# A change to a kernel

A Trainium2 kernel in raw Bass. Each change is traced through the code before it is run; then its result is given, and at the end why.

## The inputs

From the reference program:

~~~python
D_MODEL = 2048
BATCH = 1
SEQ = 256
DEPTH = 1
N_MEM = 256
NORM_EPS = 1e-6
NEG_INF = -1e30
A_HEADS = 12
A_KV_HEADS = 4
A_HEAD_DIM = 64
A_WIDTH = A_HEADS * A_HEAD_DIM
A_KV_WIDTH = A_KV_HEADS * A_HEAD_DIM
WINDOW = 128
BLOCK = 128
ROPE_THETA = 10000.0
R_HEADS = 12
R_HEAD_DIM = 64
R_WIDTH = R_HEADS * R_HEAD_DIM
DECAY_LORA = 64
ICLR_LORA = 64
N_DIR = 2
GN_EPS = 64e-5
R_SHIFT_WIDTH = 3 * R_WIDTH + N_DIR * DECAY_LORA + N_DIR * ICLR_LORA
X_HEADS = 4
X_HEAD_DIM = 128
X_WIDTH = X_HEADS * X_HEAD_DIM
N_BRANCH = 3
IN_WIDTH = (2 * A_WIDTH + 2 * A_KV_WIDTH + R_SHIFT_WIDTH + R_WIDTH
            + 2 * X_WIDTH + N_BRANCH * D_MODEL)
_first_inputs = first_inputs
_narrow_inputs = first_inputs
N_META = 16
POOL_WIDTH = D_MODEL
POOL_WINDOWS = (2, 4, 8, 16)
POOL_GROUPS = len(POOL_WINDOWS)
POOL_GROUP_DIM = POOL_WIDTH // POOL_GROUPS
LRU_WIDTH = D_MODEL
LRU_HEAD_DIM = 256
LRU_HEADS = LRU_WIDTH // LRU_HEAD_DIM
CONV_WIDTH = 4
LRU_C = 8.0
D_FF = 4 * D_MODEL
def setup_inputs(seed=0):
    out = dict(first_inputs(seed))
    for name, value in second_inputs(seed + 1).items():
        if name != "x":
            out[name + "_2"] = value
    for name, value in third_inputs(seed + 2).items():
        if name != "x":
            out[name + "_3"] = value
    return out
def setup_inputs(seed=0):
    import zlib
    import numpy as np
    out = dict(_drawn_inputs(seed))
    spreads = {}
    factors = {'meta_tokens_2': 8.0,
     'norm1_g_2': 8.0,
     'w_in_2': 3.139,
     'pool_w_2': 3.396,
     'pool_scale_2': 8.0,
     'conv_w_2': 64.0,
     'conv_b_2': 64.0,
     'gate_a_w_2': 64.0,
     'gate_a_b_2': 64.0,
     'gate_x_w_2': 64.0,
     'gate_x_b_2': 64.0,
     'lru_lambda_2': 64.0,
     'w_out_2': 3.13,
     'norm2_g_2': 64.0,
     'ln1_b_3': 2.698}
    for name, (base, spread) in spreads.items():
        noise = np.random.default_rng([zlib.crc32(name.encode()), seed]).standard_normal(out[name].shape)
        drawn = base * np.exp(spread * noise) if base else spread * noise
        out[name] = __import__('jax').numpy.asarray(drawn.astype(out[name].dtype))
    for name, factor in factors.items():
        out[name] = (out[name] * factor).astype(out[name].dtype)
    return out
~~~

## The kernel

This version passes the check below. Parts that the changes do not touch are left out, as marked.

~~~python
import numpy as np
import concourse.bass as bass
from concourse import mybir
from contextlib import ExitStack
P = 128
D = 2048
KT = D // P
T = 256
META = 16
TM = META + T
NB = T // P
HALF = KT // 2
UNIT = HALF * P
RING = 4
A_HEADS, A_KV, HD = 12, 4, 64
A_T = A_HEADS * HD // P
KV_T = A_KV * HD // P
R_HEADS = 12
PAIRS = R_HEADS * HD // P
# ... lines 20 to 22 left out
X_HEADS = 4
X_T = X_HEADS
# ... lines 25 to 43 left out
STREAM = [("plain", 14), ("mem_kv", 8), ("attn", 30), ("rwkv", 24), ("merge_a", 40), ("merge_b", 6), ("wout1", 16),
# ... lines 45 to 48 left out
for _name, _n in STREAM:
    FIRST[_name] = N_TILES
    N_TILES += _n
COUNT = dict(STREAM)
# ... lines 53 to 58 stand in the diff
ATTN_TILES = [("shift", k) for k in range(ATTN_BEFORE)] + [x for unit in ATTN_UNITS for x in unit]
BESIDE = 1 + 3
MERGE_A = 10
GO_START, GO_PREP, GO_GRAM, GO_LEVEL, GO_STEP = 8, 24, 3, 1, 1
SHIFT_TILE = 5
# ... lines 64 to 72 left out
PCOL = {}
N_PARAM = 0
for _name, _n in PARAMS:
    PCOL[_name] = N_PARAM
# ... lines 77 to 85 left out
def constants():
# ... lines 87 to 90 left out
    rot = np.zeros((P, P), f)
# ... lines 92 to 97 left out
    half = HD // 2
    inv = np.float32(10000.0) ** (-np.arange(half, dtype=f) / np.float32(half))
    ang = np.arange(T, dtype=f)[None, :] * inv.astype(f)[:, None]
    cos, sin = (np.tile(fn(ang).astype(f), (4, 1)) for fn in (np.cos, np.sin))
# ... lines 102 to 117 left out
class Steps:
    def __init__(self, sem, names):
        self.sem, self.names = sem, list(names)
        self.place = {n: k for k, n in enumerate(self.names)}
        assert len(self.place) == len(self.names), "a step's name stands twice"
        self.cursor = 0
    def at(self, name, it=None):
        n = self.place[name] + 1
        return n if it is None else it * len(self.names) + n
    def done(self, ins, name):
        assert self.names[self.cursor % len(self.names)] == name, (name, self.names[self.cursor % len(self.names)])
        self.cursor += 1
        ins.then_inc(self.sem, 1)
def need(eng, steps, name, it=None):
    eng.wait_ge(steps.sem, steps.at(name, it))
class Tile:
    def __init__(self, first, t, loops=()):
        self.first, self.t, self.loops = first, t, tuple(loops)
    def sum(self, c, m):
        for reg, per in self.loops:
            c = reg * (per * m) + c
        return c
# ... lines 140 to 163 left out
def build(nc, stream, consts, params, w2, a2, wgu, memT, xT, metaT, out):
    F, R = mybir.dt.float32, mybir.dt.float32r
# ... lines 166 to 168 left out
    with ctx:
        def sem(name):
            return ctx.enter_context(nc.semaphore(name))
        K = 1024
# ... lines 173 to 175 left out
        def at(name, offset, shape, dtype=F):
            size = 4 * int(np.prod(shape[1:]))
            assert offset + size <= slab, (name, offset + size - slab)
            return nc.alloc_sbuf_tensor_at(name, list(shape), dtype, offset=base + offset)
        raw = at("raw", 0, [P, RING, HALF, P])
# ... lines 181 to 183 left out
        par = at("par", 62 * K, [P, N_PARAM])
# ... lines 185 to 188 left out
        hw_sb = at("hw_sb", 72 * K + 384, [P, 24])
        RSTD = 72 * K + 512
        B = 74 * K
        banks = [ctx.enter_context(nc.psum_tensor(f"bank{b}", [P, 512], F)) for b in range(8)]
        def const(name):
            return cst[:, CCOL[name]:CCOL[name] + dict(CONSTS)[name]]
        def col(name, k):
            return par[:, PCOL[name]:PCOL[name] + dict(PARAMS)[name]][:, bass.ds(k, 1)]
        raw_in = [sem(f"raw_in{k}") for k in range(RING)]
        hi_ready, lo_ready, units_used = sem("hi_ready"), sem("lo_ready"), sem("units_used")
        def split_hi(act, tile, units=(0, 1)):
            if not tile.loops and tile.first + tile.t >= N_TILES + PAD:
                return
            for k in units:
                slot = (2 * tile.parity + k) % RING
                g = tile.first + tile.t
                act.wait_ge(raw_in[slot], tile.sum(16 * (g // 2 + 1), 8))
                if not tile.start:
                    act.wait_ge(units_used, tile.units(k + 1 - RING))
                nc.scalar.activation(w_hi[:, slot], raw[:, slot], ACT.Copy).then_inc(hi_ready, 1)
# ... lines 209 to 218 left out
        def product(dst, moving, slot, j, kt, first, last, n=T):
# ... lines 220 to 235 left out
        def plain_phase(pe, phase, moving, bank_free, n=T, before=None, entry=None, after=None, peel=1):
            def body(tile):
                if tile.loops or tile.t >= 2:
                    pe.wait_ge(bank_free, tile.local(1, -1))
                elif entry is not None:
                    entry(tile.t)
                first = not tile.loops and tile.t == 0
                full_tile(pe, tile, moving, n, before if first else None)
                hooked(tile, after)
            run_tiles(pe, phase, 2, body, peel=peel)
# ... lines 246 to 251 left out
        class Norm:
            def __init__(self, name, src, n, g, dst, scratch, rstd=RSTD):
# ... lines 254 to 257 left out
                self.hi, self.lo, self.sums, self.stat, self.rooted, self.known = (
                    sem(f"{name}_{b}") for b in ("hi", "lo", "sums", "stat", "rooted", "known"))
            def act_tile(self, act, kt):
                nc.scalar.activation(self.dst[:, kt, 0], self.src[:, kt], ACT.Identity, scale=col(self.g, kt)).then_inc(self.hi, 1)
# ... lines 262 to 267 left out
            def pool_tile(self, pool, kt):
                pool.wait_ge(self.sums, kt * 2 + 1)
                nc.gpsimd.tensor_tensor(self.sq[:], self.src[:, kt], self.src[:, kt], ALU.mult).then_inc(self.sums, 1)
                pool.wait_ge(self.sums, kt * 2 + 2)
                nc.gpsimd.tensor_tensor(self.acc[:], self.acc[:], self.sq[:], ALU.add).then_inc(self.sums, 1)
            def pool(self, pool, src_ready, before=0):
                pool.wait_ge(src_ready, before + 1)
                self.pool_start(pool)
                with pool.Fori(0, KT) as kt:
                    pool.wait_ge(src_ready, kt + (before + 1))
                    self.pool_tile(pool, kt)
            def pe(self, pe):
                pe.wait_ge(self.sums, 2 * KT + 1)
                nc.tensor.matmul(banks[2][:, 0:self.n], const("ones"), self.acc[:], start=True, stop=True).then_inc(self.stat, 1)
            def act_root(self, act):
                act.wait_ge(self.stat, 1)
                nc.scalar.activation(self.std[:], banks[2][:, 0:self.n], ACT.Sqrt, bias=EPS, scale=1.0 / D).then_inc(self.rooted, 1)
            def dve_rstd(self, v):
                v.wait_ge(self.rooted, 1)
                nc.vector.reciprocal(self.rstd[:], self.std[:]).then_inc(self.known, 1)
                v.wait_ge(self.known, 1)
            def ready(self, pe, k):
                pe.wait_ge(self.lo, HALF * (k + 1))
        hx = at("hx", B, [P, KT, 2, T], R)
        sg = at("sg", B + 32 * K, [P, KT, T])
        pl = at("pl", B + 48 * K, [P, 14, T])
        rkv = at("rkv", B + 62 * K, [P, 20, T])
        mkv = at("mkv", B + 82 * K, [P, 8, T])
        Z = B + 90 * K
# ... lines 297 to 299 left out
        x_norm = Norm("x_norm", x_raw, T, "norm_g", hx, B + 122 * K)
        mem_norm = Norm("mem_norm", mem_raw, T, "mem_norm_g", mem_hl, B + 126 * K, B + 129 * K)
        mem_out, plain_out = (sem(n) for n in ("mem_out", "plain_out"))
        def dve_scaled_phase(v, phase, norm, dst, out_sem, hooks=None, late=None, peel=1):
            rstd = norm.rstd[:, norm.n - T:]
            def body(tile):
                hooked(tile, hooks)
                tile_done(v, tile)
                nc.vector.tensor_tensor(dst[:, tile.local()], banks[tile.parity][:, 0:T], rstd, ALU.mult).then_inc(out_sem, 1)
                split_lo(v, tile.later())
                hooked(tile, late)
            run_tiles(v, phase, 2, body, peel=peel)
        def dve_pre_phase(v, phase, norm, tmp, pre_sem, out_sem, hooks=None):
# ... lines 313 to 328 left out
        def act_split_phase(act, phase, hooks=None, peel=1):
            def body(tile):
                split_hi(act, tile.later())
                hooked(tile, hooks)
            run_tiles(act, phase, 2, body, peel=0 if hooks is None else peel)
# ... lines 334 to 336 left out
        pads_zero, shift_copied, shift_step, agate_pre, agate_out = (
            sem(n) for n in ("pads_zero", "shift_copied", "shift_step", "agate_pre", "agate_out"))
# ... lines 339 to 341 left out
        def act_beside(act, tiles):
            for k in tiles:
                tile, kind, m, n = beside(k)
                split_hi(act, tile.later(), (0,))
                if kind == "silu":
                    act.wait_ge(agate_pre, n + 1)
                    nc.scalar.activation(sg[:, m], sa[:, n % 2], ACT.Silu).then_inc(agate_out, 1)
                split_hi(act, tile.later(), (1,))
        def dve_beside(v, tiles):
            for k in tiles:
# ... lines 352 to 354 left out
                if kind == "silu":
                    if n >= 2:
                        v.wait_ge(agate_out, n - 1)
                    nc.vector.tensor_tensor(sa[:, n % 2], psum, x_norm.rstd[:], ALU.mult).then_inc(agate_pre, 1)
# ... lines 359 to 365 left out
                nc.vector.tensor_tensor(p[:, 1:T + 1], psum, x_norm.rstd[:], ALU.mult).then_inc(shift_copied, 1)
                v.wait_ge(shift_copied, n + 1)
                nc.vector.tensor_tensor(s[:], p[:, 0:T], p[:, 2:T + 2], ALU.add).then_inc(shift_step, 1)
                v.wait_ge(shift_step, 3 * n + 1)
                nc.vector.scalar_tensor_tensor(s[:], s[:], 0.5, p[:, 1:T + 1], ALU.mult, ALU.subtract).then_inc(shift_step, 1)
                v.wait_ge(shift_step, 3 * n + 2)
                nc.vector.scalar_tensor_tensor(rkv[:, m], s[:], col("mu", m), p[:, 1:T + 1], ALU.mult, ALU.add).then_inc(shift_step, 1)
                split_lo(v, tile.later())
        def pe_beside(pe, tiles):
            for k in tiles:
                tile = beside(k)[0]
                if k < 2:
                    pe.wait_ge(mem_out, COUNT["mem_kv"] - 1 + k)
                else:
                    _, kind, _, n = beside(k - 2)
                    pe.wait_ge(agate_pre if kind == "silu" else shift_copied, n + 1)
                full_tile(pe, tile, hx)
        def unit_tiles(u):
            first = ATTN_BEFORE + sum(len(x) for x in ATTN_UNITS[:u])
# ... lines 385 to 391 stand in the diff
        sc = [at(f"sc{b}", Z + 4 * K * b, [P, 4, T]) for b in range(2)]
        pr = [at(f"pr{b}", Z + 8 * K + 4 * K * b, [P, 4, T]) for b in range(2)]
        pt = [at(f"pt{b}", Z + 16 * K + 4 * K * b, [P, 4, T]) for b in range(2)]
        mx = at("mx", Z + 24 * K, [P, 10, 4])
# ... lines 396 to 401 left out
        def exp_names(u):
            return [f"ex{u}"] * (u < len(U_ALL)) + [f"sk{u}"] * (u < A_T)
        at_a = Steps(sem("attn_act"), ["sq0"] + [f"std{b}" for b in range(4)] + ["sq1", "std4", "std5", "sq2", "std6", "std7", "vt", "vm0", "vm1"]
# ... lines 405 to 418 stand in the diff
                     + ["sc0"] + [n for u in U_ALL for n in (f"sc{u + 1}", f"tr{u}", f"pv{u}") if n != f"sc{len(U_ALL)}"])
        def heads(u):
            return [(HD * h, HD, b) for h in range(2) for b in range(NB)] if u < A_T else [(0, P, b) for b in range(NB)]
        def sc_bank(u, h):
            return banks[2 + h] if u < A_T else banks[2 + u % 2]
        def pt_bank(u, h):
            return banks[4 + h] if u < A_T else banks[4 + u % 2]
# ... lines 426 to 432 stand in the diff
                tiles = pl[:, 0:8] if k == 0 else pl[:, 8:12]
            else:
                act.wait_ge(mem_out, X_T)
                tiles = mkv[:, 0:X_T]
            at_a.done(nc.scalar.activation(sq_at[:, (0, 8, 12)[k]:(8, 12, 16)[k]], tiles, ACT.Square), f"sq{k}")
        def pe_stats(pe, which):
            for b in which:
                need(pe, at_a, "sq0" if b < 4 else "sq1" if b < 6 else "sq2")
                if b >= 5:
                    need(pe, at_a, f"std{b - 5}")
                at_p.done(nc.tensor.matmul(banks[STAT_BANK[b]][:], const("bdones" if b < 4 else "ones"), sq_at[:, 2 * b:2 * b + 2],
                                           start=True, stop=True), f"stat{b}")
        def act_roots(act, which):
            for b in which:
                need(act, at_p, f"stat{b}")
                dim = HD if b < 4 else P
                at_a.done(nc.scalar.activation(rs_at[:, 2 * b:2 * b + 2], banks[STAT_BANK[b]][:].rearrange("p (a t) -> p a t", a=2),
                                               ACT.Sqrt, bias=EPS, scale=1.0 / dim), f"std{b}")
        def dve_factors(v, which):
            for b in which:
                need(v, at_a, f"std{b}")
                at_v.done(nc.vector.reciprocal(rs_at[:, 2 * b:2 * b + 2], rs_at[:, 2 * b:2 * b + 2]), f"rstd{b}")
        def dve_normed(v, first, last, name):
            need(v, at_v, f"rstd{last // 2 - 1}")
            for k, ((buf, c), g) in list(enumerate(zip(at_src, at_g)))[first:last]:
                ins = nc.vector.scalar_tensor_tensor(buf[:, c], buf[:, c], col(g, 0), rs_at[:, k], ALU.mult, ALU.mult)
# ... lines 459 to 472 stand in the diff
                    need(act, at_p, f"tr{u - 2}")
                for n in range(len(heads(u))):
                    src = sc[u % 2][:, n] if u < A_T else sc_bank(u, 0)[:, T * n:T * n + T]
                    last = nc.scalar.activation(pr[u % 2][:, n], src, ACT.Exp, bias=ngm[:, u, n:n + 1],
                                                scale=1.0 if u < A_T else P ** -0.5, accum_out=sm[:, u, n:n + 1])
                at_a.done(last, f"ex{u}")
                if u < A_T:
# ... lines 480 to 503 stand in the diff
                    last = nc.tensor.transpose(banks[VT_BANK][:, o:o + P], pl[:, 12 + c, b * P:b * P + P], const("ident"))
# ... lines 505 to 517 stand in the diff
                if u >= 2:
                    w = u - 1 if u < A_T or u == A_T else u - 2
                    if w < A_T:
                        need(pe, at_v, f"mask{w}")
# ... lines 522 to 525 left out
                for r, n, b in heads(u):
                    q = pl[r:r + n, u if u < A_T else 8 + u - A_T, b * P:b * P + P]
                    k = pl[r:r + n, A_T + u // 3, :] if u < A_T else mkv[:, u - A_T, :]
                    last = nc.tensor.matmul(sc_bank(u, r // HD)[:, b * T:b * T + T], q, k, start=True, stop=True)
# ... lines 530 to 535 stand in the diff
                    need(pe, at_a, f"pt{u - 1}")
                for n, (r, _, b) in enumerate(heads(u)):
                    for kb in range(NB):
                        o = kb * T + b * P
                        last = nc.tensor.transpose(pt_bank(u, r // HD)[:, o:o + P], pr[u % 2][:, n, kb * P:kb * P + P], const("ident"))
                at_p.done(last, f"tr{u}")
                pe_beside(pe, others[:1])
# ... lines 543 to 548 stand in the diff
                        c = (2 * (u // 3) + h) * HD if u < A_T else (u - A_T) * P
                        v = (vtok if u < A_T else vmtok)[:, kb, c:c + rows]
                        last = nc.tensor.matmul(pv_bank(u)[h * HD:h * HD + rows, 0:T], v, pt[u % 2][:, 2 * h + kb],
                                                start=kb == 0, stop=kb == NB - 1)
# ... lines 553 to 575 stand in the diff
                    need(v, at_p, f"sc{u}")
                    if u >= 2:
                        need(v, at_a, f"ex{u - 2}")
                    mask = const("amask").rearrange("p (b k) -> p b k", b=NB)
# ... lines 580 to 599 left out
            def scale(u):
# ... lines 601 to 612 left out
                first, second, *others = unit_tiles(u)
                dve_beside(v, [first, second])
                need(v, at_p, f"pv{u}")
                v.wait_ge(agate_out, u + 1)
# ... lines 617 to 627 stand in the diff
                scale(u)
        kkn = at("kkn", B + 54 * K, [P, PAIRS, T])
        yall = kkn[:].rearrange("p a (c i) -> p a c i", c=NCH)
        v_bd = at("v_bd", B + 128 * K, [P, NCH, P])
# ... lines 632 to 647 left out
            w["ml"] = v_bd if d == 0 else at("ml1", o + 19 * K, [P, NCH, P])
            for k, n in enumerate(("s", "sx", "ad", "bb", "kd", "e1", "e2", "e3", "th")):
                w[n] = at(f"{n}_{d}", o + 8 * K + K * k, [P, T])
            dirs.append(w)
# ... lines 652 to 695 stand in the diff
            nc.gpsimd.memset(v_bd[:], 0.0).then_inc(zeroed, 1)
            for d in range(2):
                for m in (dirs[d]["abd"], dirs[d]["rbd"], dirs[d]["bbd"], dirs[d]["kbd"]):
                    nc.gpsimd.memset(m[:], 0.0).then_inc(zeroed, 1)
# ... lines 700 to 702 left out
        rw_o = Steps(sem("rwkv_pool"), ["w2t", "a2t", "vbd"] + [f"{n}{d}" for d in D2 for n in ("kbd", "rbd")]
                     + [f"{n}{d}" for d in D2 for n in ("t0_", "t1_", "ml1_")] + [f"{n}{d}" for d in D2 for n in ("u0_", "u1_")]
                     + [f"ml{l}_{d}" for l in LV if l > 1 for d in D2])
        rw_v = Steps(sem("rwkv_dve"), [f"{n}{d}" for d in D2 for n in ("u", "s", "sx")] + [f"{n}{d}" for d in D2 for n in ("ad", "bb", "t", "kd")]
# ... lines 707 to 713 left out
        rw_a = Steps(sem("rwkv_act"), [f"{n}{d}" for d in D2 for n in ("thw", "tha")] + ["vtok0"]
                     + [f"{n}{d}" for d in D2 for n in ("e1", "e2", "e3")] + [f"btok{d}" for d in D2] + [f"ktok{d}" for d in D2]
                     + [f"X{l}_{d}" for l in LV for d in D2] + [f"SA{s}_{d}" for s in ST for d in D2])
        rw_p = Steps(sem("rwkv_pe"), [f"{n}{d}" for d in D2 for n in ("zw", "za")] + ["vtok0"]
# ... lines 718 to 727 left out
        def dve_pair_tile(v, p, j):
# ... lines 729 to 731 left out
            nc.vector.tensor_tensor(dst, banks[tile.parity][:, 0:T], x_norm.rstd[:], ALU.mult).then_inc(gate_kept, 1)
# ... lines 733 to 941 left out
        def pe_rwkv(pe):
            pe.wait_ge(shift_copied, SHIFT_T)
            pe.wait_ge(agate_pre, A_T + X_T)
            with pe.Fori(0, PAIRS) as p:
# ... lines 946 to 950 left out
                def turned(bank, src):
                    for c in range(NCH):
                        last = nc.tensor.transpose(bank[:, P * c:P * c + P], src[:, c], const("ident"))
                    return last
# ... lines 955 to 961 stand in the diff
                    rw_p.done(nc.tensor.matmul(bank_of(d, 0)[:, 0:T], w2t[h], rkv[h, 18], start=True, stop=True), f"zw{d}")
                    rw_p.done(nc.tensor.matmul(bank_of(d, 1)[:, 0:T], a2t[h], rkv[h, 19], start=True, stop=True), f"za{d}")
                need(pe, rw_o, "vbd", p)
# ... lines 965 to 1061 left out
        t2 = at("gn_t2", G0 + 26 * K, [P, PAIRS, T])
        gn_o = Steps(sem("gn_pool"), ["zero"])
        gn_a = Steps(sem("gn_act"), ["gate", "sq", "std"] + [f"hi{q}" for q in range(5)])
        gn_v = Steps(sem("gn_dve"), ["sum", "mean", "center", "var", "rstd", "yn"]
                     + [f"{n}{p}" for p in range(PAIRS) for n in ("ln", "bonus", "sum", "y")]
                     + [f"lo{q}" for q in range(5)])
        gn_p = Steps(sem("gn_pe"), ["bonus0", "bonus1", "bonus2", "y0", "y1", "y2"])
# ... lines 1069 to 1078 left out
        def act_gn(act):
            need(act, rw_v, f"Y{NCH - 1}_1", PAIRS - 1)
            act.wait_ge(gate_kept, BESIDE * PAIRS)
# ... lines 1082 to 1092 left out
            gn_v.done(nc.vector.tensor_reduce(gsum[:], y24, AX.X, ALU.add), "sum")
# ... lines 1094 to 1127 left out
                gn_p.done(nc.tensor.matmul(banks[3 + b][:], const("bdones"), rkv[:, 2 * b:2 * b + 2], start=True, stop=True), f"bonus{b}")
# ... lines 1129 to 1146 left out
        def act_merge(act):
            def body(tile):
# ... lines 1149 to 1152 left out
                if b < N_BRANCH:
# ... lines 1154 to 1157 left out
                    nc.scalar.activation(gt[:, b], gpre[:, b], ACT.Sigmoid,
                                         bias=col("gate_b", rnd(tile, KT * b, 1))).then_inc(gate_out, 1)
# ... lines 1160 to 1176 left out
        def dve_merge(v):
            def body(tile):
# ... lines 1179 to 1182 left out
                if b < N_BRANCH:
                    nc.vector.tensor_tensor(gpre[:, b], banks[tile.parity][:, 0:T], x_norm.rstd[:], ALU.mult).then_inc(gate_pre, 1)
# ... lines 1185 to 1198 left out
        def pe_merge(pe):
            def body(tile):
# ... lines 1201 to 1204 left out
                if b < N_BRANCH:
                    if b < 2 and not tile.loops:
                        pe.wait_ge(gate_kept, BESIDE * PAIRS - 1 + b)
# ... lines 1208 to 1220 left out
        def act_merge_b(act):
            def body(tile):
                act.wait_ge(mg_step, tile.local(5, 5 * MERGE_A - 2))
                for b in range(N_BRANCH):
                    nc.scalar.activation(gt_b[:, b], keep[b][:, tile.local()], ACT.Sigmoid,
                                         bias=col("gate_b", tile.local(1, KT * b + MERGE_A))).then_inc(gate_out, 1)
# ... lines 1227 to 1345 left out
        lru_a = Steps(sem("lru_act"), ["tanh", "exp", "sqrt"])
        lru_v = Steps(sem("lru_dve"), ["one", "scan"])
        lru_o = Steps(sem("lru_pool"), ["ix", "sq", "b", "out"])
# ... lines 1349 to 1387 left out
                lru_o.done(nc.gpsimd.tensor_tensor(mv[:], av[:], av[:], ALU.mult), "sq")
# ... lines 1389 to 1393 left out
        def act_lru(act):
            need_lam(act)
            for tile, g, j, n in own_tiles("lru"):
# ... lines 1397 to 1405 left out
                for o in range(8):
# ... lines 1407 to 1412 left out
                    nc.scalar.activation((gx[g % 2] if ax else ga)[:, k, m], own_bank(tile, o)[:, 0:TM], ACT.Sigmoid,
                                         bias=col("gate_x_b" if ax else "gate_a_b", c)).then_inc(lru_gate, 1)
# ... lines 1415 to 1477 left out
        lam_a = Steps(sem("lam_act"), ["abs", "exp"])
        TERMS = list(range(15, 0, -2))
        lam_v = Steps(sem("lam_dve"), ["two", "inv", "z", "zz", "h15"] + [f"{n}{k}" for k in TERMS[1:] for n in ("m", "h")]
# ... lines 1481 to 1489 left out
        def dve_lam(v):
            e, z, zz, h, t = (lam_sb[:, k] for k in (0, 1, 2, 3, 4))
            def then(ins, name):
                lam_v.done(ins, name)
                need(v, lam_v, name)
            need(v, lam_a, "exp")
            then(nc.vector.tensor_scalar(t, e, 2.0, None, ALU.add), "two")
            then(nc.vector.reciprocal(t, t), "inv")
            then(nc.vector.tensor_tensor(z, e, t, ALU.mult), "z")
            then(nc.vector.tensor_tensor(zz, z, z, ALU.mult), "zz")
            then(nc.vector.tensor_scalar(h, zz, 0.0, 1.0 / TERMS[0], ALU.mult, ALU.add), "h15")
            for k in TERMS[1:]:
                then(nc.vector.tensor_tensor(h, h, zz, ALU.mult), f"m{k}")
                then(nc.vector.tensor_scalar(h, h, 1.0 / k, None, ALU.add), f"h{k}")
            then(nc.vector.scalar_tensor_tensor(h, h, 2.0, z, ALU.mult, ALU.mult), "log")
            then(nc.vector.tensor_scalar(t, par[:, PCOL["lam"]:PCOL["lam"] + KT], -1.0, 0.0, ALU.mult, ALU.max), "neg")
            then(nc.vector.tensor_tensor(t, t, h, ALU.add), "sum")
            then(nc.vector.tensor_scalar(lam_sb[:, 1], t, 8.0, None, ALU.mult), "s8")
            then(nc.vector.tensor_scalar(lam_sb[:, 2], t, -8.0, None, ALU.mult), "n8")
# ... lines 1509 to 1551 left out
        def dve_add_phase(v, phase, dst, scale, out_sem, norm=None):
# ... lines 1553 to 1561 left out
        class Mlp:
# ... lines 1563 to 1600 left out
            def act(self, act, hooks=None, last=None):
                def up(tile, g):
# ... lines 1603 to 1608 left out
                    nc.scalar.activation(self.q[b][:], self.r[b][:], ACT.Square).then_inc(self.sq, 1)
                    act.wait_ge(self.sq, self.nth(tile, 1, g))
# ... lines 1611 to 1619 left out
            def dve(self, v, hooks=None):
                def up(tile, g):
# ... lines 1622 to 1625 left out
                    if not (self.is_group(g, 0) and self.early(tile, g)):
                        v.wait_ge(self.sq, self.nth(tile, -1, g))
# ... lines 1628 to 1646 left out
            def pe(self, pe, before, after=None, entry=None, last=None):
                def up(tile, g):
                    if self.is_group(g, 0) and self.early(tile, g) and entry is not None:
                        entry(tile.t)
                    if not self.early(tile, g):
                        pe.wait_ge(self.relu, self.nth(tile, -1, g))
                    elif not self.is_group(g, 0):
                        pe.wait_ge(self.out, self.nth(tile, -1, g))
                    first = self.is_group(g, 0) and not tile.loops and tile.t == 0
                    full_tile(pe, tile, self.moving, T, before if first else None)
                    if first and after is not None:
                        after()
                def down(tile, g):
                    if self.early(tile, g):
                        pe.wait_ge(self.relu, self.nth(tile, KT - 1, g))
                    else:
                        pe.wait_ge(self.out, self.nth(tile, -1, g))
                    def hidden_ready(k):
                        pe.wait_ge(self.lo, self.nth(tile, HALF * (k + 1) - tile.t, g))
                    full_tile(pe, tile, self.hid, T, hidden_ready if self.early(tile, g) else None)
                    self.last_hooked(tile, g, last)
                self.groups(pe, up, down, SHIFT_TILE // 2 + 2 if last else 1)
# ... lines 1669 to 1763 left out
        g_o = Steps(sem("gla_pool"), ["zero"])
        g_a = Steps(sem("gla_act"), ["csq"] + [f"cstd{b}" for b in range(4)] + [f"idn{h}" for h in H4] + ["abs", "exp", "ln"]
# ... lines 1766 to 1770 left out
        g_v = Steps(sem("gla_dve"), ["crs0", "crs1", "min", "la"] + [f"sum{h}" for h in H4] + ["rest", "crs2", "crs3", "cy", "dec", "qd"]
                    + ["ke", "ki", "clo0", "clo1", "sc0", "sc1"] + state_names(0) + state_names(1) + ["ors0"] + state_names(2) + ["on0", "ors1"]
                    + state_names(3) + ["on1", "oy0", "oy1", "ors2", "on2", "ors3", "olo0", "olo1", "on3", "oy2", "olo2", "oy3", "olo3"])
        g_p = Steps(sem("gla_pe"), [f"cst{b}" for b in range(4)] + [f"z{h}" for h in H4]
# ... lines 1775 to 1789 left out
        def act_gla(act):
# ... lines 1791 to 1844 left out
            after = {1: [conv_roots], 2: [log_sigmoid], 5: [decays], 7: [conv_hi], 9: [keys_by_token],
# ... lines 1846 to 1857 left out
        def dve_gla(v):
# ... lines 1859 to 1930 left out
            after = {1: [lambda: conv_factors([0])], 2: [lambda: conv_factors([1])], 3: [log_sums], 4: [lambda: conv_factors([2])],
# ... lines 1932 to 1949 left out
        def pe_gla(pe):
# ... lines 1951 to 1974 left out
            def values_by_token(which):
                pe.wait_ge(gp_out, 1 + 2 * GLA_H + (4 if which[0] == 0 else GLA_VT))
# ... lines 1977 to 2015 left out
            after = {1: [conv_sums, decay_gates], 9: [keys_by_token], 10: [scores], 13: [lambda: values_by_token((0, 2))],
# ... lines 2017 to 2029 left out
        class LayerNorm:
            def __init__(self, name, x, g, b, dst, scratch):
# ... lines 2032 to 2037 left out
                self.o = Steps(sem(name + "_pool"), ["shifted", "sum", "square", "squares"])
                self.a = Steps(sem(name + "_act"), ["shift", "mu", "std"] + last)
                order = ["musq", "var", "mean", "cen0", "cen1", "rstd", "nrm0", "nrm1", "cen2", "lo0", "nrm2", "lo1", "cen3", "nrm3", "lo2", "lo3"]
                self.v = Steps(sem(name + "_dve"), [n for n in order if dst is not None or not n.startswith("lo")])
                self.p = Steps(sem(name + "_pe"), ["shift", "mean", "var"])
# ... lines 2043 to 2047 left out
            def pool(self, pool, src_ready, before=0):
                pool.wait_ge(src_ready, before + 1)
                for acc in (self.acc, self.acc2):
                    nc.gpsimd.memset(acc[:], 0.0).then_inc(self.quarter, 1)
                with pool.Fori(0, KT // 4) as kt:
                    pool.wait_ge(src_ready, kt + (before + 1))
# ... lines 2054 to 2058 left out
                with pool.Fori(0, KT) as kt:
                    pool.wait_ge(src_ready, kt + (before + 1))
# ... lines 2061 to 2063 left out
                    self.o.done(nc.gpsimd.tensor_tensor(self.acc[:], self.acc[:], self.d[:], ALU.add), "sum")
# ... lines 2065 to 2073 left out
            def pe(self, pe):
                need(pe, self.o, "squares", KT - 1)
                for bank, acc, name in ((2, self.acc, "mean"), (3, self.acc2, "var")):
                    self.p.done(nc.tensor.matmul(banks[bank][:, 0:T], const("ones"), acc[:], start=True, stop=True), name)
# ... lines 2078 to 2124 left out
            def ready(self, pe, k):
                need(pe, self.v, f"lo{2 * k + 1}")
# ... lines 2127 to 2133 left out
        def _(sp):
            for k in range(RING):
                sp.dma_start(raw[:, k], stream[k]).then_inc(raw_in[k], 16)
            rounds = N_UNITS // RING
            by_round = stream[0:RING * rounds].rearrange("(n k) p j c -> n k p j c", k=RING)
            with sp.Fori(1, rounds) as n:
                for k in range(RING):
                    sp.wait_ge(lo_ready, n * RING + (k + 1 - RING))
                    sp.dma_start(raw[:, k], by_round[n, k]).then_inc(raw_in[k], 16)
            for u in range(RING * rounds, N_UNITS):
                sp.wait_ge(lo_ready, u + 1 - RING)
                sp.dma_start(raw[:, u % RING], stream[u]).then_inc(raw_in[u % RING], 16)
# ... lines 2146 to 2169 left out
        def _(act):
            act.dma_start(par[:], params).then_inc(in_par, 16)
# ... lines 2172 to 2186 left out
            act.wait_ge(in_par, 16)
            split_all(x_norm, in_x)
            def after_plain0():
                x_norm.act_root(act)
# ... lines 2191 to 2201 stand in the diff
            act_merge_b(act)
            act.wait_ge(in_meta, 16)
            act_norm_phase(act, "wout1", norm1, wout1_out)
            act_func_phase(act, "gpool", gpl, gpool_pre, PO, ACT.Sigmoid, gpool_out, {0: lambda: norm1.act_root(act)})
# ... lines 2206 to 2218 left out
        def _(v):
# ... lines 2220 to 2222 left out
            for t in range(RING // 2):
                split_lo(v, Tile(0, t))
            v.wait_ge(in_par, 16)
            split_all(x_norm)
# ... lines 2227 to 2237 stand in the diff
            dve_merge_b(v)
            dve_wout1(v)
            dve_pre_phase(v, "gpool", norm1, gpl, gpool_pre, gpool_out, {0: lambda: norm1.dve_rstd(v)})
            dve_pre_phase(v, "gelu", norm1, gel, gelu_pre, gelu_out)
# ... lines 2242 to 2250 left out
            mlp3.dve(v)
            ln2.dve(v)
        @block.tensor
        def _(pe):
# ... lines 2255 to 2267 stand in the diff
            plain_phase(pe, "wout1", mg, wout1_out, before=lambda k: pe.wait_ge(mg_lo, HALF * (k + 1)),
                        entry=lambda t: pe.wait_ge(gate_pre, N_BRANCH * MERGE_A))
            plain_phase(pe, "gpool", u1, gpool_pre, before=lambda k: norm1.ready(pe, k), after={0: lambda: norm1.pe(pe)},
                        entry=lambda t: pe.wait_ge(wout1_out, KT - 1 + t))
            plain_phase(pe, "gelu", u1, gelu_pre, entry=lambda t: pe.wait_ge(gpool_pre, KT - 1 + t))
            pe_pool(pe)
            pe_lru(pe)
            plain_phase(pe, "glru", u1, glru_pre, entry=lambda t: pe.wait_ge(vl_copied, KT))
            plain_phase(pe, "wout2", mg2, wout2_out, before=lambda k: pe.wait_ge(mg2_lo, HALF * (k + 1)),
                        entry=lambda t: pe.wait_ge(glru_pre, KT - 1 + t))
            mlp2.pe(pe, lambda k: norm2.ready(pe, k), lambda: norm2.pe(pe), lambda t: pe.wait_ge(wout2_out, KT - 1 + t))
            pe_conv3(pe)
            pe_gla(pe)
            plain_phase(pe, "wout3", mix, wout3_out, before=lambda k: need(pe, g_v, ("clo1", "olo3")[k]),
                        entry=lambda t: pe.wait_ge(gp_out, COUNT["gla"] - 1 + t),
                        after={SHIFT_TILE: lambda: ln1.pe_shift(pe)}, peel=SHIFT_TILE // 2 + 2)
            ln1.pe(pe)
            mlp3.pe(pe, lambda k: ln1.ready(pe, k), entry=lambda t: pe.wait_ge(wout3_out, KT - 1 + t),
# ... lines 2286 to 2296 left out
    tiles = {"shift": full_tiles(rs), "silu": full_tiles(np.concatenate([by_pairs(ag), rg, xg], 1))}
# ... lines 2298 to 2365 left out
~~~

## The check

Each version is built for the chip and then run in the instruction-level simulator with its race detector on. The run must end, and the outputs must be finite and agree with the reference within bounds. A version can fail by a data race, a semaphore race, a deadlock, NaN or inf, wrong values, a read of memory that it has not written, or a refusal by the build. The simulator fills memory that was never written with NaN and refuses most reads of bytes that still belong to an earlier tile. The race detector takes semaphore waits and drains, with what follows from them, as order. Queue order serves between TensorE's matmuls and transposes, except in the row-tile case below; on another engine it does not order a compute instruction's write after an earlier compute instruction's read, whatever the distance. It also counts as data races, when nothing orders them, two engines on one PSUM bank and 32-partition quadrant, reads included; two matmuls from different row tiles of one tiling mode into one bank and quadrant; and two Pool instructions in which different Q7 cores both read or both write the same 16 partitions, the cores being counted from each operand's start partition. A wait on an engine's compute instruction covers its earlier compute instructions. Most reads of SBUF or PSUM bytes last written under another tensor's name are refused, padding included.

## Change 1, to the kernel above

~~~diff
--- before.py
+++ after.py
@@ -53,6 +53,7 @@
 PAD = RING // 2
 N_UNITS = 2 * (N_TILES + PAD)
 SHIFT_T = 3 * PAIRS + 2
+ATTN_FIRST = 4
 ATTN_BEFORE = 6
 ATTN_UNITS = [[("silu", u if u < A_T else A_T + PAIRS + u - A_T), ("shift", ATTN_BEFORE + u)]
               + ([("shift", ATTN_BEFORE + A_T + X_T + u)] if ATTN_BEFORE + A_T + X_T + u < SHIFT_T else []) for u in range(A_T + X_T)]
@@ -385,7 +386,7 @@
             return list(range(first, first + len(ATTN_UNITS[u])))
         sq_at = at("sq_at", B + 32 * K, [P, 16, T])
         rs_at = sq_at
-        tmp_at = at("tmp_at", Z, [P, 8, T])
+        rope_tmp = [at(f"rope_tmp{b}", B + (122, 130)[b] * K, [P, 2, T]) for b in range(2)]
         vtok = at("vtok", Z + 32 * K, [P, NB, KV_T * P])
         vmtok = at("vmtok", Z + 34 * K, [P, NB, X_T * P])
         U_ALL = range(A_T + X_T)
@@ -405,14 +406,13 @@
                      + exp_names(0) + [n for u in U_ALL for n in exp_names(u + 1) + [f"pt{u}"]])
         def attn_dve_names():
             names = [f"rstd{b}" for b in range(6)] + ["norm"]
-            names += [f"{s}{b}" for b in range(4) for s in ("sin", "cos", "rope")]
+            names += [f"{s}{b}" for b in range(4) for s in ("sin", "cos", "rope")] + ["rstd6", "rstd7", "xnorm"]
             def soft(u):
                 return [f"{s}{u}" for s in (("mask", "max", "msk", "neg", "dsk") if u < A_T else ("max", "neg"))]
             names += soft(0)
             for u in U_ALL:
                 names += soft(u + 1) if u + 1 < len(U_ALL) else []
                 names += ([f"den{u}"] if u < A_T else []) + [f"rd{u}", f"pr{u}", f"y{u}"]
-                names += [["rstd6"], ["rstd7"], ["xnorm"]][u] if u < 3 else []
             return names
         at_v = Steps(sem("attn_dve"), attn_dve_names())
         at_p = Steps(sem("attn_pe"), [f"stat{b}" for b in range(8)] + [f"rot{b}" for b in range(4)] + ["vt", "vm0", "vm1"]
@@ -426,7 +426,7 @@
         def pv_bank(u):
             return banks[6 + u % 2]
         STAT_BANK = [3, 4, 5, 6, 7, 3, 4, 5]
-        VT_BANK, VM_BANK, ROT_BANK = 5, (6, 5), (2, 3, 7, 4)
+        VT_BANK, VM_BANK, ROT_BANK = 5, (6, 5), (2, 3, 7, 6)
         def act_squares(act, k):
             if k < 2:
                 act.wait_ge(plain_out, (8, 12)[k])
@@ -459,14 +459,14 @@
             at_v.done(ins, name)
         def act_attn(act):
             act.wait_ge(mem_out, COUNT["mem_kv"])
-            act_beside(act, (0, 1))
-            act_beside(act, [2])
+            act_beside(act, [0])
             need(act, at_p, "vt")
             at_a.done(nc.scalar.activation(vtok[:], banks[VT_BANK][:].rearrange("p (b c) -> p b c", b=NB), ACT.Copy), "vt")
             for b in range(NB):
                 need(act, at_p, f"vm{b}")
                 at_a.done(nc.scalar.activation(vmtok[:, b], banks[VM_BANK[b]][:], ACT.Copy), f"vm{b}")
-            act_beside(act, range(3, ATTN_BEFORE))
+                act_beside(act, [1 + b])
+            act_beside(act, range(3, ATTN_FIRST))
             def exps(u):
                 need(act, at_v, f"neg{u}")
                 if u >= 2:
@@ -480,24 +480,29 @@
                     need(act, at_v, f"dsk{u}")
                     at_a.done(nc.scalar.activation(es[:, u], es[:, u], ACT.Exp), f"sk{u}")
             exps(0)
+            act_beside(act, range(ATTN_FIRST, ATTN_BEFORE))
             for u in U_ALL:
                 first, *others = unit_tiles(u)
                 if u + 1 < len(U_ALL):
                     exps(u + 1)
                 act_beside(act, [first])
+                act_kk_root(act, u)
                 need(act, at_p, f"tr{u}")
                 for h in range(2 if u < A_T else 1):
                     last = nc.scalar.activation(pt[u % 2][:, 2 * h:2 * h + 2],
                                                 pt_bank(u, h)[:].rearrange("p (b q) -> p b q", b=NB), ACT.Copy)
                 at_a.done(last, f"pt{u}")
                 act_beside(act, others)
+                if u == A_T - 1:
+                    act_kk_squares(act)
+        def pe_rotated(pe):
+            need(pe, at_v, "norm")
+            for b in range(4):
+                at_p.done(nc.tensor.matmul(banks[ROT_BANK[b]][:], const("rot"), pl[:, 2 * b:2 * b + 2], start=True, stop=True), f"rot{b}")
         def pe_attn(pe):
             pe_beside(pe, [0])
-            need(pe, at_v, "norm")
             need(pe, at_a, "std7")
-            for b in range(4):
-                at_p.done(nc.tensor.matmul(banks[ROT_BANK[b]][:], const("rot"), pl[:, 2 * b:2 * b + 2], start=True, stop=True), f"rot{b}")
-            pe_beside(pe, [1])
+            need(pe, at_v, "rope3")
             for b in range(NB):
                 for c in range(KV_T):
                     o = (b * KV_T + c) * P
@@ -505,13 +510,12 @@
             at_p.done(last, "vt")
             for b in range(NB):
                 if b == 1:
-                    pe_beside(pe, [2])
+                    pe_beside(pe, [1])
                     need(pe, at_a, "vt")
                 for c in range(X_T):
                     last = nc.tensor.transpose(banks[VM_BANK[b]][:, c * P:c * P + P], mkv[:, 4 + c, b * P:b * P + P], const("ident"))
                 at_p.done(last, f"vm{b}")
-            pe_beside(pe, range(3, ATTN_BEFORE))
-            need(pe, at_v, "rope3")
+            pe_beside(pe, range(2, ATTN_FIRST))
             def scores(u):
                 if u == A_T:
                     need(pe, at_v, "xnorm")
@@ -530,6 +534,7 @@
                 at_p.done(last, f"sc{u}")
             def values(u):
                 first, *others = unit_tiles(u)
+                pe_kk(pe, u)
                 pe_beside(pe, [first])
                 need(pe, at_v, f"pr{u}")
                 if u >= 1:
@@ -543,6 +548,8 @@
                 need(pe, at_a, f"pt{u}")
                 if u >= 2:
                     need(pe, at_v, f"y{u - 2}")
+                if u in KK_UNITS:
+                    need(pe, kk_a, f"root{KK_UNITS.index(u)}")
                 for h in range(2 if u < A_T else 1):
                     rows = HD if u < A_T else P
                     for kb in range(NB):
@@ -553,23 +560,30 @@
                 at_p.done(last, f"pv{u}")
                 pe_beside(pe, others[1:])
             scores(0)
+            pe_beside(pe, range(ATTN_FIRST, ATTN_BEFORE))
             for u in U_ALL:
                 if u + 1 < len(U_ALL):
                     scores(u + 1)
                 values(u)
-        def dve_attn(v):
-            dve_beside(v, (0, 1))
+        def dve_rope(v, which):
             need(v, at_v, "norm")
-            for b in range(4):
+            for b in which:
                 need(v, at_p, f"rot{b}")
                 cos, sin = (const(n).unsqueeze(1).broadcast_to([P, 2, T]) for n in ("cos", "sin"))
                 two = pl[:, 2 * b:2 * b + 2]
-                t2 = tmp_at[:, 2 * b:2 * b + 2]
+                t2 = rope_tmp[b % 2][:]
+                if b >= 2:
+                    need(v, at_v, f"rope{b - 2}")
                 at_v.done(nc.vector.tensor_tensor(t2, banks[ROT_BANK[b]][:].rearrange("p (a t) -> p a t", a=2), sin, ALU.mult), f"sin{b}")
                 at_v.done(nc.vector.tensor_tensor(two, two, cos, ALU.mult), f"cos{b}")
                 need(v, at_v, f"cos{b}")
                 at_v.done(nc.vector.tensor_tensor(two, two, t2, ALU.add), f"rope{b}")
-            dve_beside(v, range(2, ATTN_BEFORE))
+        def dve_attn(v):
+            dve_beside(v, [0])
+            dve_factors(v, [7])
+            dve_beside(v, [1])
+            dve_normed(v, 8, 16, "xnorm")
+            dve_beside(v, range(2, ATTN_FIRST))
             def soft(u):
                 nb = len(heads(u))
                 if u < A_T:
@@ -617,11 +631,9 @@
                 m = u if u < A_T else 12 + u - A_T
                 at_v.done(nc.vector.tensor_tensor(sg[:, m], pv_bank(u)[:, 0:T], sg[:, m], ALU.mult), f"y{u}")
                 dve_beside(v, others)
-                if u < 2:
-                    dve_factors(v, [6 + u])
-                elif u == 2:
-                    dve_normed(v, 8, 16, "xnorm")
+                dve_kk(v, u)
             soft(0)
+            dve_beside(v, range(ATTN_FIRST, ATTN_BEFORE))
             for u in U_ALL:
                 if u + 1 < len(U_ALL):
                     soft(u + 1)
@@ -652,44 +664,48 @@
         ks = at("ks", B + 82 * K + 17 * K, [P, T])
         keep = [at("gate0", B + 122 * K, [P, PAIRS, T]), at("gate1", B + 48 * K, [P, PAIRS, T]), rkv[:, PAIRS:2 * PAIRS]]
         gate_kept = sem("gate_kept")
-        sq_kk = at("sq_kk", B + 109 * K, [P, PAIRS, T])
-        nrm_kk = at("nrm_kk", B + 90 * K, [P, PAIRS, T])
+        nrm_kk = at("nrm_kk", B + 48 * K, [P, PAIRS, T])
         THIRDS = range(3)
+        KK_UNITS = [A_T + b for b in THIRDS]
         kk_a = Steps(sem("kk_act"), [f"sq{b}" for b in THIRDS] + ["tanh"] + [f"root{b}" for b in THIRDS])
-        kk_v = Steps(sem("kk_dve"), [f"max{b}" for b in THIRDS] + [f"raw{b}" for b in THIRDS] + ["half"] + [f"{n}{b}" for b in THIRDS for n in ("inv", "kk")])
+        kk_v = Steps(sem("kk_dve"), [f"{n}{b}" for b in THIRDS for n in ("max", "inv")] + ["half"] + [f"kk{b}" for b in THIRDS])
         kk_p = Steps(sem("kk_pe"), [f"stat{b}" for b in THIRDS])
         zeroed = sem("rwkv_zeroed")
         def third(ap, b):
             return ap[:, 2 * b:2 * b + 2]
-        def act_kk(act):
-            need(act, at_p, f"pv{A_T + X_T - 1}")
+        def act_kk_squares(act):
+            need(act, at_p, f"sc{A_T - 1}")
+            act.wait_ge(shift_step, 3 * sum(x[0] == "shift" for x in ATTN_TILES[:unit_tiles(A_T)[0]]))
             for b in THIRDS:
                 for p in (2 * b, 2 * b + 1):
-                    last = nc.scalar.activation(sq_kk[:, p], rkv[:, PAIRS + p], ACT.Square, scale=col("k_k", p))
+                    last = nc.scalar.activation(nrm_kk[:, p], rkv[:, PAIRS + p], ACT.Square, scale=col("k_k", p))
                 kk_a.done(last, f"sq{b}")
             kk_a.done(nc.scalar.activation(rkv[:, 18], rkv[:, 18], ACT.Tanh), "tanh")
-            for b in THIRDS:
-                need(act, kk_v, f"max{b}")
-                kk_a.done(nc.scalar.activation(third(nrm_kk, b), third(nrm_kk, b), ACT.Sqrt), f"root{b}")
-        def dve_kk(v):
-            for b in THIRDS:
-                need(v, kk_p, f"stat{b}")
-                kk_v.done(nc.vector.tensor_scalar(third(nrm_kk, b), banks[2 + b][:].rearrange("p (a t) -> p a t", a=2), 1e-24, None,
-                                                  ALU.max), f"max{b}")
-            for b in THIRDS:
-                for p in (2 * b, 2 * b + 1):
-                    last = nc.vector.tensor_scalar(kkn[:, p], rkv[:, PAIRS + p], col("k_k", p), None, ALU.mult)
-                kk_v.done(last, f"raw{b}")
-            kk_v.done(nc.vector.tensor_scalar(hw_sb[:], par[:, PCOL["w0"]:PCOL["w0"] + 24], 0.5, None, ALU.mult), "half")
-            for b in THIRDS:
+        def pe_kk(pe, u):
+            if u in KK_UNITS:
+                b = KK_UNITS.index(u)
+                need(pe, at_v, f"y{u - 2}")
+                need(pe, kk_a, f"sq{b}")
+                kk_p.done(nc.tensor.matmul(pv_bank(u)[:], const("bdones"), third(nrm_kk, b), start=True, stop=True), f"stat{b}")
+        def act_kk_root(act, u):
+            if u in KK_UNITS:
+                b = KK_UNITS.index(u)
+                need(act, kk_p, f"stat{b}")
+                kk_a.done(nc.scalar.activation(third(nrm_kk, b), pv_bank(u)[:].rearrange("p (a t) -> p a t", a=2), ACT.Sqrt), f"root{b}")
+        def dve_kk(v, u):
+            if u in KK_UNITS:
+                b = KK_UNITS.index(u)
                 need(v, kk_a, f"root{b}")
+                kk_v.done(nc.vector.tensor_scalar(third(nrm_kk, b), third(nrm_kk, b), 1e-12, None, ALU.max), f"max{b}")
+                need(v, kk_v, f"max{b}")
                 kk_v.done(nc.vector.reciprocal(third(nrm_kk, b), third(nrm_kk, b)), f"inv{b}")
-                need(v, kk_v, f"inv{b}")
-                kk_v.done(nc.vector.tensor_tensor(third(kkn, b), third(kkn, b), third(nrm_kk, b), ALU.mult), f"kk{b}")
-        def pe_kk(pe):
-            for b in THIRDS:
-                need(pe, kk_a, f"sq{b}")
-                kk_p.done(nc.tensor.matmul(banks[2 + b][:], const("bdones"), third(sq_kk, b), start=True, stop=True), f"stat{b}")
+            elif u == A_T + X_T - 1:
+                kk_v.done(nc.vector.tensor_scalar(hw_sb[:], par[:, PCOL["w0"]:PCOL["w0"] + 24], 0.5, None, ALU.mult), "half")
+                need(v, kk_v, "inv2")
+                for b in THIRDS:
+                    for p in (2 * b, 2 * b + 1):
+                        last = nc.vector.scalar_tensor_tensor(kkn[:, p], rkv[:, PAIRS + p], col("k_k", p), nrm_kk[:, p], ALU.mult, ALU.mult)
+                    kk_v.done(last, f"kk{b}")
         def pool_kk(pool):
             need(pool, at_p, f"pv{A_T + X_T - 1}")
             pool.wait_ge(agate_out, A_T + X_T)
@@ -955,7 +971,7 @@
                 go(GO_START)
                 pe.wait_ge(rw_v.sem, p * len(rw_v.names))
                 need(pe, kk_a, "tanh")
-                need(pe, kk_v, "max2")
+                need(pe, at_v, f"y{A_T + X_T - 1}")
                 for d in D2:
                     need(pe, rw_o, "a2t", p)
                     h = halves()[d]
@@ -2191,11 +2207,10 @@
                 act_lam(act)
                 split_all(mem_norm, in_mem, (0,))
             act_split_phase(act, "plain", {0: after_plain0, 1: lambda: split_all(mem_norm, in_mem, (1,)), 8: lambda: act_squares(act, 0),
-                                           9: lambda: act_roots(act, range(4))}, peel=COUNT["plain"] // 2)
-            act_split_phase(act, "mem_kv", {0: lambda: mem_norm.act_root(act), 1: lambda: act_squares(act, 1), 2: lambda: act_roots(act, (4, 5)),
-                                            5: lambda: act_squares(act, 2), 7: lambda: act_roots(act, (6, 7))}, peel=COUNT["mem_kv"] // 2)
+                                           9: lambda: act_roots(act, range(4)), 12: lambda: act_squares(act, 1), 13: lambda: act_roots(act, (4, 5))}, peel=COUNT["plain"] // 2)
+            act_split_phase(act, "mem_kv", {0: lambda: mem_norm.act_root(act), 4: lambda: act_squares(act, 2),
+                                            5: lambda: act_roots(act, (6, 7))}, peel=COUNT["mem_kv"] // 2)
             act_attn(act)
-            act_kk(act)
             act_rwkv(act)
             act_gn(act)
             act_merge(act)
@@ -2227,11 +2242,11 @@
             dve_scaled_phase(v, "plain", x_norm, pl, plain_out, {0: lambda: x_norm.dve_rstd(v)},
                              {0: lambda: split_all(mem_norm, (0,)), 1: lambda: split_all(mem_norm, (1,)),
                               **{10 + b: lambda b=b: dve_factors(v, [b]) for b in range(4)}}, peel=COUNT["plain"] // 2)
-            dve_scaled_phase(v, "mem_kv", mem_norm, mkv, mem_out, {0: lambda: mem_norm.dve_rstd(v)}, {1: lambda: dve_lam(v), 3: lambda: dve_factors(v, [4]),
-                              4: lambda: dve_factors(v, [5]), 5: lambda: dve_normed(v, 0, 8, "norm")},
+            dve_scaled_phase(v, "mem_kv", mem_norm, mkv, mem_out, {0: lambda: mem_norm.dve_rstd(v)}, {0: lambda: dve_factors(v, [4]), 1: lambda: dve_lam(v), 2: lambda: dve_factors(v, [5]),
+                              3: lambda: dve_normed(v, 0, 8, "norm"), 5: lambda: dve_rope(v, (0, 1)), 6: lambda: dve_rope(v, (2, 3)),
+                              7: lambda: dve_factors(v, [6])},
                              peel=COUNT["mem_kv"] // 2)
             dve_attn(v)
-            dve_kk(v)
             dve_rwkv(v)
             dve_gn(v)
             dve_merge(v)
@@ -2255,13 +2270,11 @@
             def x_stat():
                 pe.wait_ge(in_cst, 16)
                 x_norm.pe(pe)
-            plain_phase(pe, "plain", hx, plain_out, before=lambda k: x_norm.ready(pe, k), after={1: x_stat, 8: lambda: pe_stats(pe, range(4))}, peel=COUNT["plain"] // 2)
-            STATS = {0: lambda: mem_norm.pe(pe), 1: lambda: pe_stats(pe, (4, 5)),
-                     6: lambda: pe_stats(pe, (6, 7))}
+            plain_phase(pe, "plain", hx, plain_out, before=lambda k: x_norm.ready(pe, k), after={1: x_stat, 8: lambda: pe_stats(pe, range(4)), 12: lambda: pe_stats(pe, (4, 5))}, peel=COUNT["plain"] // 2)
+            STATS = {0: lambda: mem_norm.pe(pe), 4: lambda: (pe_stats(pe, (6, 7)), pe_rotated(pe))}
             plain_phase(pe, "mem_kv", mem_hl, mem_out, before=lambda k: mem_norm.ready(pe, k), after=STATS, peel=COUNT["mem_kv"] // 2,
                         entry=lambda t: pe.wait_ge(plain_out, COUNT["plain"] - 1 + t))
             pe_attn(pe)
-            pe_kk(pe)
             pe_rwkv(pe)
             pe_merge(pe)
             pe_merge_b(pe)
~~~

### Trace

1. The diff in order.
   - `ATTN_FIRST = 4` splits the six "before" tiles 4 + 2.
   - `tmp_at` (Z) becomes `rope_tmp[0/1]` at B+122K and B+130K, 2 KiB each.
   - `attn_dve_names` puts rstd6, rstd7 and xnorm after rope3.
   - `ROT_BANK` becomes (2, 3, 7, 6).
   - `act_attn` interleaves beside tiles 1, 2 with vm0, vm1 and calls the kk helpers inside the units.
   - `pe_attn` loses the rotations (now `pe_rotated`), waits on rope3 first, and moves `pe_beside(pe, [1])` between vm0 and vm1.
   - `values` gains `pe_kk` and a wait on root.
   - `dve_attn` gives rope to `dve_rope` and does rstd7 and xnorm early.
   - The kk chain: `nrm_kk` moves to B+48K, statistics move to `pv_bank`, the maximum is taken after the root, and kkn is formed by one fused op per tile.
   - `pe_rwkv` waits on the last y instead of max2.
   - The hooks of plain and mem_kv are renumbered, and the separate kk calls go.

2. Step names against program order. DVE: rstd0..3 at plain late hooks 10..13; then mem_kv late 0 gives rstd4, 2 gives rstd5, 3 gives norm, 5 and 6 give rope0..3, 7 gives rstd6; `dve_attn` gives rstd7 and xnorm. This is the new list. ACT: sq0, std0..3, sq1 (12), std4,5 (13), sq2 and std6,7 in mem_kv. PE: stat0..3, stat4,5, stat6,7, rot0..3, vt. All three match, so `done` asserts nothing.

3. Does an early hook deadlock? ACT hook 12 waits `plain_out` 12, which is DVE tile 11. PE tile 11 needs units split in the bodies of tile 9, since two tiles are split beforehand (`range(RING // 2)`) and each body splits `tile.later()`. In mem_kv, sq2 at hook 4 waits `mem_out` 4, from DVE tile 3; norm comes at late 3; PE's hook after tile 4 waits for both. DVE late 5 needs rot0 and rot1, issued before PE tile 5. No cycle.

4. Rotation banks. rot0 in bank 2 follows `mem_norm.act_root`: DVE waited on `rooted` before norm. rot1 in bank 3 follows std5, rot2 in bank 7 std4, rot3 in bank 6 std3; the matching rstd steps precede norm, and PE waits on norm. Banks 4 and 5 hold stat6 and stat7, hence the new 6. A collision does not occur.

5. `rope_tmp`. Block 2 reuses buffer 0 after `need(v, at_v, "rope0")`, block 3 buffer 1 after rope1. Buffer 0 covers B+122K..124K, which is also vtok (Z+32K). ACT writes vtok after PE's vt, which follows rope3 on PE, so the reads are over. Each buffer is written by sin before it is read. Whether some other tensor lies at B+130K is in lines left out.

6. The start of `pe_attn`, with waits removed or moved. Old order: beside 0, rotations, beside 1, vt, vm0. New order: `pe_beside(pe, [0])`, `need(pe, at_a, "std7")`, `need(pe, at_v, "rope3")`, vt, vm0, and only in the `b == 1` branch `pe_beside(pe, [1])`. In `pe_beside`, k < 2 gives `pe.wait_ge(mem_out, COUNT["mem_kv"] - 1 + k)`: with 8 tiles, k = 0 waits for 7 and k = 1 for 8.
   The vm0 loop reads `mkv[:, 4 + c, b * P:b * P + P]` for c = 0..3: mkv tiles 4, 5, 6 and 7, tokens 0..127.
   Tile 7 is written by DVE in `nc.vector.tensor_tensor(dst[:, tile.local()], ...).then_inc(out_sem, 1)`, the increment that takes `mem_out` from 7 to 8. So `mem_out` 7 covers tiles 0..6 only. Is tile 7 covered by another wait?

7. Candidates for that cover.
   - rope3: DVE runs `dve_rope(v, (2, 3))` as the late hook of tile 6. The body order is hook, tile_done, output, split_lo, late, so rope3 precedes the output of tile 7. The old rope3 stood in `dve_attn`, after all eight outputs; the new one does not.
   - std7: ACT hook 5 of mem_kv, depending on stat7, which PE issues after tile 4. This is earlier still.
   - The operand waits of beside tile 0 are in unseen lines, but its low halves are `tile.later()` of mem_kv tile 6, two ahead, and split there. A wait for its own units gives DVE's tile 6 body, not tile 7's output.
   - vt: PE's own queue, reading pl. vm0 waits on nothing of ACT's.
   - PE queue order says only that matmul tile 7 came first; DVE's evacuation of bank 1 into mkv is a later act on another engine.
   So PE's read of `mkv[:, 7, 0:128]` and DVE's write of it have no wait between them. In time DVE probably finishes during beside tile 0, so the value may well be right, but the Trainium skill's overview states that the engines run independently and synchronize only through semaphores.

8. vm1, tokens 128..255, follows beside 1 and so `mem_out` 8; that half is ordered. The fault is vm0, c = 3 alone. Bank 6 for vm0 follows rope3, so PSUM is clean there.

9. The kk chain, briefly. Squares write pl tiles 0..5 (B+48K..54K) after sc5, the last read of those queries. They read rkv 6..11 and 18. The wait is 3 times 16 = 48 shift steps: 6 before, 6 second tiles, 4 third tiles (16..19), and 18 is among them. For u = 6, stat0 writes bank 6 after y4; root0 reads it, and pv6 waits on root0. Max then inverse have a self-wait; `kkn` follows inv2. No fault shows here.

10. xnorm in place: pl 8..11 and mkv 0..3 were last read by sq1 and sq2, closed through std7 to rstd7. PE's X scores still wait on xnorm. Beside tiles 2 and 3 take their splits from ACT beside 0 and 1, so the interleave runs on.

11. Forecast: the run should reach its end with plausible values, but the read of mkv tile 7 in vm0 is ordered by no semaphore on any schedule, which the race detector would report. The other moved accesses are closed by waits, apart from the unseen layout at B+130K. A data race is the first failure expected.

Verdict before the run: it fails with a data race (chance of passing: 10 in 100).

### Result

The version failed with a data race.

~~~text
RaceCondition: Single-core race (core 0)
READ(mkv_63) without proper synchronization with prior op WRITE(mkv_63) which is DVE instruction #152, but this READ is only synchronized with DVE instructions through #151.
Prior Instruction I-4555 : DVE TensorTensor wait:S[units_used]>=44 out=[dt.float32@mkv_63_set+1792:[[2048, 128], [1, 256]]] in=[dt.float32@bank1_set:[[512, 128], [1, 256]], dt.float32@mem_norm_rstd_74_set:[[256, 128], [1, 256]]] op=AluOpType.mult  update:S[mem_out]++1
Current Instruction I-9828 :  PE Matmult out=[dt.float32@bank6_set+384:[[512, 128], [1, 128]]] in=[dt.float32@cst_52_set:[[3392, 128], [1, 128]], dt.float32@mkv_63_set+1792:[[2048, 128], [1, 128]]] start_tensor_calc=True stop_tensor_calc=True is_transpose=True tile_size=(128, 128) tile_position=(0, 0)  update:S[attn_pe]++1
~~~

## Trying a fix

Steps 6 and 7 found this fault. `mkv_63_set+1792` is tile 7 (7 × 256), with tokens 0..127 read by I-9828, the c = 3 transpose of vm0 into bank 6 at column 384. I-4555 is DVE #152, whose `mem_out` increment is the eighth; PE's waits reach only #151. A wait for all eight before vm0 suffices.

~~~diff
--- before.py
+++ after.py
@@ -509,4 +509,5 @@
                     last = nc.tensor.transpose(banks[VT_BANK][:, o:o + P], pl[:, 12 + c, b * P:b * P + P], const("ident"))
             at_p.done(last, "vt")
+            pe.wait_ge(mem_out, COUNT["mem_kv"])
             for b in range(NB):
                 if b == 1:
~~~

The eighth increment of `mem_out` is attached to the write of mkv tile 7, so the new wait orders vm0 after all eight tiles. It cannot close a cycle: the DVE write needs only PE's mem_kv tile 7 and earlier work, all issued before it. Beside tile 1 repeats the same wait harmlessly. The remaining risk is a second fault later, in the moved kk chain or its reuse of B+48K, where some lines are left out. Chance of passing: 85 in 100.

The patched version passed the check.

The run confirms that the wait closes the race and that the check finds no second fault behind it; the patched version was not run on a chip. The patch cures the fault and keeps the whole change. The wait is a little wider than the fault: the transposes of mkv tiles 4 to 6 in `vm0` now wait for tile 7 too, while `vt` stays ahead of it. By the same argument a wait just before c = 3 of `vm0` would also serve; that was not run.

## Why change 1 failed

The check takes semaphore waits and drains, with what follows from them, as order between engines, and the Trainium skill's overview states that engines synchronize only through semaphores. Before the change, `pe_beside(pe, [1])` stood ahead of `vt` and carried the wait for all eight outputs.

A chip could be harmed: when PE is held on `rope3`, only seven transposes precede the read while DVE's write is still to come. How often that would happen is not run.

The trace in hindsight. Steps 6 and 7 decided it, and step 8's narrowing to c = 3 of `vm0` held.

Step 7's remark on beside tile 0's operand waits and step 10's on what xnorm's tiles were last read by rested partly on left-out lines. Step 5 left B+130K open; the patched version leaves that buffer alone and passes, so the check found no fault there. Step 7 thought the value "may well be right"; the failing run stopped at the race, so that stays not run. No second fault was named, and none showed.

To carry over. When a call that also carried a semaphore wait is moved later on its queue, list what each read or write now ahead of it must follow, and check that the remaining waits reach the last such access, not only the one before it.
